# Move the retention head-norm's inverse square root and shift from the vector engine to GpSimd in the sample attention and retention phase

A Trainium2 kernel in raw Bass, reviewed for correctness before it was run.

## The reference

~~~python
import jax, jax.numpy as jnp
from jax import lax
import numpy as np
D_MODEL = 1024
BATCH = 1
SEQ = 2048
DEPTH = 1
DEC_BATCH = 8
DEC_SEQ = 1
PAST_LEN = 16384
PAGE_SIZE = 128
HEAD_DIM = 128
RET_HEADS = 4
RET_W = RET_HEADS * HEAD_DIM
MLA_HEADS = 4
MLA_NOPE = 128
MLA_ROPE = 64
MLA_V = 128
MLA_W = MLA_HEADS * MLA_V
Q_LORA = 384
KV_LORA = 256
MEM_HEADS = 4
MEM_W = MEM_HEADS * HEAD_DIM
N_MEM = 256
D_MIX = RET_W + MLA_W + MEM_W
RET_CHUNK = 128
Q_BLOCK = 128
ROPE_BASE = 10000.0
EPS = 1e-6
MLA_SCALE = (MLA_NOPE + MLA_ROPE) ** -0.5
MEM_SCALE = HEAD_DIM ** -0.5
IN_SIZES = (RET_W, RET_W, RET_W, Q_LORA, KV_LORA, MLA_ROPE, MEM_W, D_MIX)
D_IN = RET_W * 3 + Q_LORA + KV_LORA + MLA_ROPE + MEM_W + D_MIX
kernel_name = 'hybrid_retention_mla_memory_step'
def _split_cols(z, sizes):
    out, o = [], 0
    for s in sizes:
        out.append(z[..., o:o + s])
        o += s
    return out
def rms_norm(x, g):
    xf = x.astype(jnp.float32)
    y = xf * lax.rsqrt(jnp.mean(xf * xf, axis=-1, keepdims=True) + EPS)
    return (y * g.astype(jnp.float32)).astype(x.dtype)
def rope(x, pos):
    d = x.shape[-1]
    inv = ROPE_BASE ** (-jnp.arange(0, d, 2, dtype=jnp.float32) / d)
    ang = pos.astype(jnp.float32)[:, None] * inv[None, :]
    if x.ndim == 4:
        ang = ang[:, None, :]
    c = jnp.cos(ang).astype(x.dtype)
    s = jnp.sin(ang).astype(x.dtype)
    x1, x2 = x[..., : d // 2], x[..., d // 2:]
    return jnp.concatenate([x1 * c - x2 * s, x2 * c + x1 * s], axis=-1)
def retention(q, k, v, state0):
    B, T, H, dk = q.shape
    dv = v.shape[-1]
    chunk = RET_CHUNK if T % RET_CHUNK == 0 else T
    n = T // chunk
    f32 = jnp.float32
    log_g = jnp.log1p(-jnp.exp2(-5.0 - jnp.arange(H, dtype=f32)))
    idx = jnp.arange(chunk, dtype=f32)
    diff = idx[:, None] - idx[None, :]
    intra = jnp.where(diff[None] >= 0, jnp.exp(jnp.maximum(diff, 0.0)[None] * log_g[:, None, None]), 0.0)
    q_dec = jnp.exp((idx[:, None] + 1.0) * log_g[None, :])
    k_dec = jnp.exp((chunk - 1.0 - idx)[:, None] * log_g[None, :])
    s_dec = jnp.exp(chunk * log_g)
    def to_chunks(a):
        return a.astype(f32).reshape(B, n, chunk, H, a.shape[-1]).transpose(1, 0, 2, 3, 4)
    def step(S, inp):
        qb, kb, vb = inp
        sc = jnp.einsum('bihd,bjhd->bhij', qb, kb) * intra[None]
        o = (jnp.einsum('bhij,bjhe->bihe', sc, vb)
             + jnp.einsum('bihd,bhde->bihe', qb * q_dec[None, :, :, None], S))
        S = S * s_dec[None, :, None, None] + jnp.einsum('bjhd,bjhe->bhde', kb * k_dec[None, :, :, None], vb)
        return S, o
    S, o = lax.scan(step, state0.astype(f32), (to_chunks(q), to_chunks(k), to_chunks(v)))
    o = o.transpose(1, 0, 2, 3, 4).reshape(B, T, H, dv)
    return o.astype(v.dtype), S.astype(state0.dtype)
def head_norm(o, g):
    B, T, H, dv = o.shape
    of = o.astype(jnp.float32)
    mu = jnp.mean(of, axis=-1, keepdims=True)
    var = jnp.mean((of - mu) ** 2, axis=-1, keepdims=True)
    y = ((of - mu) * lax.rsqrt(var + EPS)).reshape(B, T, H * dv)
    return (y * g.astype(jnp.float32)).astype(o.dtype)
def project(h, pos, norm_g, w_in, qnorm_g, w_uq, w_uk, kvnorm_g):
    B, T, _ = h.shape
    z = rms_norm(h, norm_g) @ w_in
    rq, rk, rv, cq, ckv, kpe, mq, gate = _split_cols(z, IN_SIZES)
    rq = rope(rq.reshape(B, T, RET_HEADS, HEAD_DIM), pos)
    rk = rope(rk.reshape(B, T, RET_HEADS, HEAD_DIM), pos) * (HEAD_DIM ** -0.5)
    rv = rv.reshape(B, T, RET_HEADS, HEAD_DIM)
    q = jnp.einsum('btc,chd->bthd', rms_norm(cq, qnorm_g), w_uq)
    q_nope = q[..., :MLA_NOPE]
    q_pe = rope(q[..., MLA_NOPE:], pos)
    q_lat = jnp.einsum('bthd,chd->bthc', q_nope, w_uk)
    ckv = rms_norm(ckv, kvnorm_g)
    kpe = rope(kpe, pos)
    mq = mq.reshape(B, T, MEM_HEADS, HEAD_DIM)
    return rq, rk, rv, q_lat, q_pe, ckv, kpe, mq, gate
def mla_prompt(q_lat, q_pe, ckv, kpe):
    B, S, H, C = q_lat.shape
    nb = S // Q_BLOCK
    qlb = q_lat.reshape(B, nb, Q_BLOCK, H, C).transpose(1, 0, 2, 3, 4)
    qpb = q_pe.reshape(B, nb, Q_BLOCK, H, MLA_ROPE).transpose(1, 0, 2, 3, 4)
    kpos = jnp.arange(S)
    def blk(args):
        ql, qp, i = args
        s = jnp.einsum('bqhc,bkc->bhqk', ql, ckv) + jnp.einsum('bqhr,bkr->bhqk', qp, kpe)
        qpos = i * Q_BLOCK + jnp.arange(Q_BLOCK)
        s = jnp.where(kpos[None, :] <= qpos[:, None], s.astype(jnp.float32) * MLA_SCALE, -jnp.inf)
        p = jax.nn.softmax(s, axis=-1).astype(ckv.dtype)
        return jnp.einsum('bhqk,bkc->bqhc', p, ckv)
    o = lax.map(blk, (qlb, qpb, jnp.arange(nb)))
    return o.transpose(1, 0, 2, 3, 4).reshape(B, S, H, C)
def mla_sample(q_lat, q_pe, ckv_new, kpe_new, pool_ckv, pool_kpe, page_table):
    DB, T, H, C = q_lat.shape
    ckv_past = pool_ckv[page_table].reshape(DB, -1, KV_LORA)
    kpe_past = pool_kpe[page_table].reshape(DB, -1, MLA_ROPE)
    P = ckv_past.shape[1]
    s_past = jnp.einsum('bqhc,bkc->bhqk', q_lat, ckv_past) + jnp.einsum('bqhr,bkr->bhqk', q_pe, kpe_past)
    s_new = jnp.einsum('bqhc,bkc->bhqk', q_lat, ckv_new) + jnp.einsum('bqhr,bkr->bhqk', q_pe, kpe_new)
    causal = jnp.tril(jnp.ones((T, T), dtype=bool))
    s_new = jnp.where(causal, s_new.astype(jnp.float32) * MLA_SCALE, -jnp.inf)
    s = jnp.concatenate([s_past.astype(jnp.float32) * MLA_SCALE, s_new], axis=-1)
    p = jax.nn.softmax(s, axis=-1).astype(ckv_new.dtype)
    return (jnp.einsum('bhqk,bkc->bqhc', p[..., :P], ckv_past)
            + jnp.einsum('bhqk,bkc->bqhc', p[..., P:], ckv_new))
def mem_kv(mem, mem_norm_g, w_mem_kv):
    B, M, _ = mem.shape
    kv = rms_norm(mem, mem_norm_g) @ w_mem_kv
    k = kv[..., :MEM_W].reshape(B, M, MEM_HEADS, HEAD_DIM)
    v = kv[..., MEM_W:].reshape(B, M, MEM_HEADS, HEAD_DIM)
    return k, v
def mem_attend(q, mk, mv):
    B, T = q.shape[:2]
    s = jnp.einsum('bthd,bmhd->bhtm', q, mk).astype(jnp.float32) * MEM_SCALE
    p = jax.nn.softmax(s, axis=-1).astype(mv.dtype)
    return jnp.einsum('bhtm,bmhd->bthd', p, mv).reshape(B, T, MEM_W)
def merge(h, ret_o, mla_lat, mem_o, gate, ret_gn_g, w_uv, w_out):
    B, T, _ = h.shape
    ret = head_norm(ret_o, ret_gn_g)
    mla = jnp.einsum('bthc,chd->bthd', mla_lat, w_uv).reshape(B, T, MLA_W)
    cat = jnp.concatenate([ret, mla, mem_o], axis=-1) * jax.nn.silu(gate)
    return h + cat @ w_out
def setup_inputs(seed: int = 0) -> dict:
    key = jax.random.key(seed)
    ks = jax.random.split(key, 24)
    f32 = jnp.float32
    N_PAGES = PAST_LEN // PAGE_SIZE
    n_used = DEC_BATCH * N_PAGES
    N_PHYS = n_used + n_used // 4
    nrm = lambda k, shape, scale: jax.random.normal(k, shape, f32) * scale
    gain = lambda k, shape: 1.0 + 0.02 * jax.random.normal(k, shape, f32)
    perm = jax.random.permutation(ks[6], N_PHYS)
    page_table = perm[:n_used].reshape(DEC_BATCH, N_PAGES).astype(jnp.int32)
    return {
        'x_prompt': nrm(ks[0], (BATCH, SEQ, D_MODEL), 1.0),
        'x_sample': nrm(ks[1], (DEC_BATCH, DEC_SEQ, D_MODEL), 1.0),
        'mem_prompt': nrm(ks[2], (BATCH, N_MEM, D_MODEL), 1.0),
        'cache_ckv': nrm(ks[3], (DEPTH, N_PHYS, PAGE_SIZE, KV_LORA), 1.0),
        'cache_kpe': nrm(ks[4], (DEPTH, N_PHYS, PAGE_SIZE, MLA_ROPE), 1.0),
        'page_table': page_table,
        'state_ret': nrm(ks[5], (DEPTH, DEC_BATCH, RET_HEADS, HEAD_DIM, HEAD_DIM), 0.1),
        'cache_mem_k': nrm(ks[7], (DEPTH, DEC_BATCH, N_MEM, MEM_HEADS, HEAD_DIM), 1.0),
        'cache_mem_v': nrm(ks[8], (DEPTH, DEC_BATCH, N_MEM, MEM_HEADS, HEAD_DIM), 1.0),
        'norm_g': gain(ks[9], (DEPTH, D_MODEL)),
        'w_in': nrm(ks[10], (DEPTH, D_MODEL, D_IN), D_MODEL ** -0.5),
        'ret_gn_g': gain(ks[11], (DEPTH, RET_W)),
        'mla_qnorm_g': gain(ks[12], (DEPTH, Q_LORA)),
        'w_uq': nrm(ks[13], (DEPTH, Q_LORA, MLA_HEADS, MLA_NOPE + MLA_ROPE), Q_LORA ** -0.5),
        'w_uk': nrm(ks[14], (DEPTH, KV_LORA, MLA_HEADS, MLA_NOPE), KV_LORA ** -0.5),
        'mla_kvnorm_g': gain(ks[15], (DEPTH, KV_LORA)),
        'w_uv': nrm(ks[16], (DEPTH, KV_LORA, MLA_HEADS, MLA_V), KV_LORA ** -0.5),
        'mem_norm_g': gain(ks[17], (DEPTH, D_MODEL)),
        'w_mem_kv': nrm(ks[18], (DEPTH, D_MODEL, 2 * MEM_W), D_MODEL ** -0.5),
        'w_out': nrm(ks[19], (DEPTH, D_MIX, D_MODEL), D_MIX ** -0.5),
        'final_norm_g': gain(ks[20], (D_MODEL,)),
    }
def reference(x_prompt, x_sample, mem_prompt, cache_ckv, cache_kpe, page_table, state_ret, cache_mem_k, cache_mem_v,
              norm_g, w_in, ret_gn_g, mla_qnorm_g, w_uq, w_uk, mla_kvnorm_g, w_uv, mem_norm_g, w_mem_kv, w_out,
              final_norm_g):
    T_p = x_prompt.shape[1]
    T_s = x_sample.shape[1]
    pos_p = jnp.arange(T_p, dtype=jnp.int32)
    pos_s = PAST_LEN + jnp.arange(T_s, dtype=jnp.int32)
    hp, hs = x_prompt, x_sample
    ckv_p_l, kpe_p_l, ret_p_l, mk_p_l, mv_p_l = [], [], [], [], []
    ckv_s_l, kpe_s_l, ret_s_l = [], [], []
    for l in range(DEPTH):
        rq, rk, rv, q_lat, q_pe, ckv, kpe, mq, gate = project(
            hp, pos_p, norm_g[l], w_in[l], mla_qnorm_g[l], w_uq[l], w_uk[l], mla_kvnorm_g[l])
        state0 = jnp.zeros((hp.shape[0], RET_HEADS, HEAD_DIM, HEAD_DIM), dtype=hp.dtype)
        ret_o, ret_state = retention(rq, rk, rv, state0)
        mla_lat = mla_prompt(q_lat, q_pe, ckv, kpe)
        mk, mv = mem_kv(mem_prompt, mem_norm_g[l], w_mem_kv[l])
        mem_o = mem_attend(mq, mk, mv)
        hp = merge(hp, ret_o, mla_lat, mem_o, gate, ret_gn_g[l], w_uv[l], w_out[l])
        ckv_p_l.append(ckv); kpe_p_l.append(kpe); ret_p_l.append(ret_state); mk_p_l.append(mk); mv_p_l.append(mv)
        rq, rk, rv, q_lat, q_pe, ckv, kpe, mq, gate = project(
            hs, pos_s, norm_g[l], w_in[l], mla_qnorm_g[l], w_uq[l], w_uk[l], mla_kvnorm_g[l])
        ret_o, ret_state = retention(rq, rk, rv, state_ret[l])
        mla_lat = mla_sample(q_lat, q_pe, ckv, kpe, cache_ckv[l], cache_kpe[l], page_table)
        mem_o = mem_attend(mq, cache_mem_k[l], cache_mem_v[l])
        hs = merge(hs, ret_o, mla_lat, mem_o, gate, ret_gn_g[l], w_uv[l], w_out[l])
        ckv_s_l.append(ckv); kpe_s_l.append(kpe); ret_s_l.append(ret_state)
    y_prompt = rms_norm(hp, final_norm_g)
    y_sample = rms_norm(hs, final_norm_g)
    return (y_prompt, y_sample,
            jnp.stack(ckv_p_l), jnp.stack(kpe_p_l), jnp.stack(ret_p_l), jnp.stack(mk_p_l), jnp.stack(mv_p_l),
            jnp.stack(ckv_s_l), jnp.stack(kpe_s_l), jnp.stack(ret_s_l))
_drawn_inputs = setup_inputs
def setup_inputs(seed=0):
    import zlib
    import numpy as np
    out = dict(_drawn_inputs(seed))
    spreads = {}
    factors = {'cache_ckv': 8.0,
     'cache_kpe': 8.0,
     'ret_gn_g': 71.991,
     'mla_qnorm_g': 8.0,
     'mla_kvnorm_g': 8.994,
     'mem_norm_g': 23.714,
     'final_norm_g': 25.174,
     'cache_mem_k': 7.934,
     'cache_mem_v': 6.682}
    for name, (base, spread) in spreads.items():
        noise = np.random.default_rng([zlib.crc32(name.encode()), seed]).standard_normal(out[name].shape)
        drawn = base * np.exp(spread * noise) if base else spread * noise
        out[name] = __import__('jax').numpy.asarray(drawn.astype(out[name].dtype))
    for name, factor in factors.items():
        out[name] = (out[name] * factor).astype(out[name].dtype)
    return out
~~~

## The kernel before

This version passed the check below.

Parts that the change does not touch are left out, as marked.

~~~python
from contextlib import ExitStack
import numpy as np
import concourse.bass as bass
from concourse import mybir
F32 = mybir.dt.float32
F32R = mybir.dt.float32r
I32 = mybir.dt.int32
ALU = mybir.AluOpType
ACT = mybir.ActivationFunctionType
AX_X = mybir.AxisListType.X
RMAX = bass.bass_isa.ReduceOp.max
P = 128
D = 1024
SEQ = 2048
DEC = 8
PAST = 16384
PAGE = 128
HEADS = 4
HD = 128
ROPE = 64
QL = 384
KVL = 256
NMEM = 256
MIX = 3 * HEADS * HD
W3 = HEADS * HD
NAT = 3 * W3 + QL + KVL + ROPE
TRN = W3 + MIX
D_IN = NAT + TRN
KD = D // P
BLOCKS = SEQ // P
EPS = 1e-6
MLA_SCALE = float((HD + ROPE) ** -0.5)
MEM_SCALE = float(HD ** -0.5)
O_RQ, O_RK, O_RV, O_CQ, O_CKV, O_KPE, O_MQ, O_GATE = 0, 512, 1024, 1536, 1920, 2176, 2240, 2752
# ... lines 35 to 40 left out
class Room:
# ... lines 42 to 44 left out
    def sb(self, name, shape, dt=F32):
        return self.ctx.enter_context(self.nc.sbuf_tensor(f"{self.tag}_{name}", shape, dt))
    def ps(self, name, shape, dt=F32):
        return self.ctx.enter_context(self.nc.psum_tensor(f"{self.tag}_{name}", shape, dt))
    def sem(self, name):
        self.sems.append(self.nc.alloc_semaphore(f"{self.tag}_{name}"))
# ... lines 51 to 73 left out
SW = 2 * P
QUAD = 4
STRIPES = ([("N", O_CQ + c, min(SW, O_MQ - O_CQ - c)) for c in range(0, O_MQ - O_CQ, SW)]
           + [("R", O_RQ + c, SW) for c in range(0, 2 * W3, SW)]
           + [("N", O_RV + c, SW) for c in range(0, W3, SW)] + [("T", NAT + c, SW) for c in range(0, TRN, SW)])
MEM_STRIPES = 2 * W3 // SW
MEM_TILES = 2 * MEM_STRIPES
KEY_TILES = HEADS // 2
EARLY = MEM_TILES + KEY_TILES
HALF = KD // 2
PAIRS = 2 + BLOCKS // 2
SAMPLE = 2 + BLOCKS
ROWS_AT = (11, 14)
# ... lines 87 to 108 left out
def project(nc, t):
    with ExitStack() as ctx:
# ... lines 111 to 123 left out
        with ExitStack() as early:
            def first(name, shape, dt=F32):
                return early.enter_context(nc.sbuf_tensor(f"pn_{name}", shape, dt))
# ... lines 127 to 162 left out
        TURNS = 2 * SAMPLE + 1
# ... lines 164 to 571 left out
BATCHES = BLOCKS // BATCH4
WIDE = BATCH4 * P
STAGES = 7
BANKS = 8
TURNS_OF = ("ckv0", "ckv1", "kp", "cq0", "cq1", "cq2")
PRODUCTS = tuple(f"{k}{n}" for k in "kvq" for n in range(HEADS)) + ("pe0", "pe0s", "pe1", "pe1s")
TURN_AFTER = 10
LAST_PRODUCTS = [k for k in PRODUCTS if k[0] in "kv"] + [k for k in PRODUCTS if k[0] == "p"] + [k for k in PRODUCTS if k[0] == "q"]
# ... lines 580 to 617 left out
class Begin:
    def __init__(self, nc, ctx, early):
        def sb(to, name, shape, dt=F32R):
            return to.enter_context(nc.sbuf_tensor(f"begin_{name}", shape, dt))
# ... lines 622 to 625 left out
        self.arrived, self.second = [nc.alloc_semaphore(f"begin_{n}") for n in ("arrived", "second")]
        self.st_out = [nc.alloc_semaphore(f"begin_st_out{j}") for j in range(STAGES)]
        self.landed = []
        self.sems = [self.arrived, self.second] + self.st_out
    def take(self, nc, early):
        self.keys1, self.query1, self.q_rot1, self.value0, self.value1 = [
            early.enter_context(nc.sbuf_tensor(f"begin_{n}", [P, 2, WIDE], F32R)) for n in ("keys1", "query1", "q_rot1", "value0", "value1")]
def prompt_latent_prepare(nc, t, begin, early):
    with ExitStack() as ctx:
        r = Room(nc, ctx, "lp")
        with ExitStack() as latents:
            zc = latents.enter_context(nc.sbuf_tensor("lp_zc", [P, 2, BATCH4, QL + KVL + ROPE], F32))
# ... lines 638 to 684 left out
        with nc.Block() as block:
# ... lines 686 to 770 left out
            def _(act):
# ... lines 772 to 779 left out
                def high_part(g):
# ... lines 781 to 794 left out
                    elif what == "turn":
                        if i >= 2:
                            act.wait_ge(mm_ok, index["prod", i - 2, "pe1s"] + 1)
                        act.copy(xT[:, i % 2, 0, part(k), :], ps[:, g % BANKS, :]).then_inc(act_ok, 1)
                    else:
# ... lines 800 to 820 left out
            def _(dve):
                link = linker(dve, chain)
                def root(i):
                    dve.wait_ge(sq_ok, squared(i + 1))
                    v = stat[:, 0, :, :].rearrange("p a x -> p (a x)")
# ... lines 826 to 834 left out
                def norm(i, n):
                    j = i % 2
                    if n == 0:
                        if i >= 1:
                            dve.wait_ge(mm_ok, index["turn", i - 1, "cq2"] + 1)
                        if i >= 2:
                            dve.wait_ge(new_out[j], 32 * (i // 2))
# ... lines 842 to 923 left out
            def _(pe):
                THREE = ((0, 0), (1, 0), (0, 1))
# ... lines 926 to 943 left out
                def product(g):
                    _, i, k = tiles[g]
                    j = i % 2
                    if k == "k0":
                        pe.wait_ge(dve_ok, low[index["turn", i, "ckv1"]])
                        pe.wait_ge(w_lo, 1)
                    if k == "v0":
                        pe.wait_ge(w_lo, 2)
                    if k in ("q0", "pe0"):
                        pe.wait_ge(dve_ok, low[index["turn", i, "cq2"]])
                    if k == "q0":
                        pe.wait_ge(w_lo, 3)
# ... lines 956 to 982 left out
CHUNK = 4
AHEAD = 2
ROWS = AHEAD + 1
RING = 4
PAIR = 2 * P
PAIRS_Q = BLOCKS // 2
class Ahead:
    def __init__(self, nc, ctx):
        def sb(name, shape, dt=F32R):
            return ctx.enter_context(nc.sbuf_tensor(f"ahead_{name}", shape, dt))
# ... lines 993 to 996 left out
        self.w_in = [nc.alloc_semaphore(f"ahead_w_in{c}") for c in range(3)]
        self.gate_in, self.cat_in, self.w_hi, self.w_ok, self.silu_ok, self.gated_ok, self.hi_ok, self.lo_ok = [
            nc.alloc_semaphore(f"ahead_{n}") for n in "gate_in cat_in w_hi w_ok silu_ok gated_ok hi_ok lo_ok".split()]
        self.cat_out = [nc.alloc_semaphore(f"ahead_cat_out{j}") for j in range(2)]
        self.sems = self.w_in + self.cat_out + [self.gate_in, self.cat_in, self.w_hi, self.w_ok, self.silu_ok, self.gated_ok, self.hi_ok, self.lo_ok]
JC = MIX // P
AHEAD_COLS = 5 * 2 * D + 4 * MIX
def prompt_latent_attention(nc, t, begin, early, last):
    with ExitStack() as ctx:
        r = Room(nc, ctx, "la")
        r.sems.extend(begin.sems)
        def of_head(name, b, j):
            return (early if b == 0 else ctx).enter_context(nc.sbuf_tensor(f"la_{name}{b}_{j}", [P, 2, WIDE], F32R))
# ... lines 1010 to 1083 left out
        LAST = (HEADS - 1) * PAIRS_Q
        w_rows = t["w_out"].rearrange("a (j p) n -> p (a j) n", p=P)
        gate0 = ahead.gate[:, :, :]
        U = len(units)
        W_HIGH = [(U - 5, 0), (U - 5, 2), (U - 4, 0), (U - 4, 2)]
        W_LOW = [(U - 5, 2), (U - 4, 0), (U - 4, 2), (U - 4, 4)]
        SILU = [(U - 3, 4), (U - 2, 0), (U - 2, 2)]
        GATED = [(U - 2, 0), (U - 2, 2), (U - 2, 4)]
        CAT_HIGH = [(U - 2, 4), (U - 2, 6), (U - 1, 0)]
        CAT_LOW = [(U - 2, 6), (U - 1, 0), (U - 1, 2)]
# ... lines 1094 to 1097 left out
        with nc.Block() as block:
            @block.sync
            def _(sp):
                for u, (h, p) in enumerate(units):
# ... lines 1102 to 1104 left out
                    if u == LAST:
                        sp.wait_ge(pv_ps, first_group[LAST])
                        for c in range(3):
                            sp.dma_start(ahead.raw[c][:, :, :], w_rows[:, 2 * c:2 * c + 2, :]).then_inc(ahead.w_in[c], 16)
# ... lines 1109 to 1113 left out
            def _(pool):
                for h in range(HEADS):
                    b = h % 2
                    if h >= 2:
                        pool.wait_ge(pv_ps, first_group[(h - 1) * PAIRS_Q])
                    for j in range(BATCHES):
                        cols = slice(j * WIDE, (j + 1) * WIDE)
# ... lines 1121 to 1135 left out
            def _(dve):
# ... lines 1137 to 1147 left out
                def bias(u, q):
                    s, n = u % ROWS, len(chunks(u, q))
                    dve.wait_ge(s_ok, first_chunk[u][q] + n)
                    link(dve.reduce_max(soft[:, s, q, 0:1], chunk_max[:, s, q, 0:n], AX_X))
                    dve.tensor_scalar(soft[:, s, q, 1:2], soft[:, s, q, 0:1], -MLA_SCALE, None, ALU.mult).then_inc(bias_ok, 1)
                def normalise(u, q):
                    s = u % ROWS
                    n = (2 * units[u][1] + q + 1) * P
                    dve.wait_ge(exp_ok, 2 * u + q + 1)
                    link(dve.reciprocal(soft[:, s, q, 3:4], soft[:, s, q, 2:3]))
                    dve.tensor_scalar(row[:, s, q, 0:n], row[:, s, q, 0:n], soft[:, s, q, 3:4], None, ALU.mult).then_inc(row_ok, 1)
# ... lines 1159 to 1192 left out
            def _(act):
                def exp(u, q):
                    s = u % ROWS
                    n = (2 * units[u][1] + q + 1) * P
                    act.wait_ge(bias_ok, 2 * u + q + 1)
                    act.activation(row[:, s, q, 0:n], row[:, s, q, 0:n], ACT.Exp, bias=soft[:, s, q, 1:2], scale=MLA_SCALE,
                                   accum_out=soft[:, s, q, 2:3]).then_inc(exp_ok, 1)
                def high_part(u, g):
                    n = first_group[u] + g
                    w = width(u, g)
                    act.wait_ge(pT_ps, n + 1)
                    if n >= RING:
                        act.wait_ge(pv_ps, n - RING + 1)
                    act.copy(ph[:, n % RING, 0:w], ps_p[:, n % RING, 0:w]).then_inc(ph_ok, 1)
                for what, u, n in order():
# ... lines 1208 to 1224 left out
                    elif what == "cat":
                        act.wait_ge(pv_ps, first_group[u + 1])
                        if u >= 2:
                            act.wait_ge(cat_out[u % 2], 16 * (u // 2))
                        act.copy(cat[:, u % 2, :], ps_o[:, 0:PAIR]).then_inc(cat_ok, 1)
            @block.tensor
            def _(pe):
                arrived = set()
                def score(u, q, n):
                    h, p = units[u]
                    b = h % 2
                    for j in range(p // 2 + 1):
                        if (h, j) not in arrived:
# ... lines 1238 to 1242 left out
                            else:
                                pe.wait_ge(in_[b][j], 64 * (h // 2 + ((b, j) not in there)))
                            if h == 0 and j >= 1:
                                pe.wait_ge(kp_in[j], 16)
# ... lines 1247 to 1274 left out
                def values(u, g):
# ... lines 1276 to 1280 left out
                    if ("v", h, g // 2) not in arrived:
# ... lines 1282 to 1284 left out
                        else:
                            pe.wait_ge(v_in[b][g // 2], 16 * (h // 2 + ((b, g // 2) not in there)))
                    pe.wait_ge(pl_ok, n + 1)
                    for x in range(2):
# ... lines 1289 to 1296 left out
                        mm = pe.matmul(out, xv[:, 1, of], ph[:, n % RING, cols], start=False, stop=end)
                    mm.then_inc(pv_ps, 1)
                for what, u, n in order():
                    if what == "score":
# ... lines 1301 to 1308 left out
def merge(nc, t, ahead, ident, h):
    with ExitStack() as ctx:
# ... lines 1311 to 1349 left out
        SAMPLE_AT = {4: (0, 1), 6: (2,), 8: (3,), 10: (4,), JC: (5,)}
        with nc.Block() as block:
# ... lines 1352 to 1404 left out
            def _(dve):
                for m in (gated_ok, lo_ok, h_ok, y_ok):
                    m.start(dve)
                STEPS = 2 + 11
# ... lines 1409 to 1539 left out
GP = 16
TPP = PAGE * GP // P
STEPS = DEC * PAST // (PAGE * GP)
SUB = P // GP
VW = KVL + 2
QUADS = 4
TQ = TPP // QUADS
QR = P // QUADS
SETS = DEC // QUADS
PER_SET = STEPS // SETS
PAGES_SEEN = GP // QUADS
CH = (KVL + ROPE) // QR
ROWS_Q = QUADS * HEADS
DEEP = 4
STRIDE = STEPS // BLOCKS
PIECES = ((0, 4), (4, 8), (8, 10))
def gather(pool, t, index, g, nat, kp, sem):
    where = bass.IndirectOffsetOnAxis(ap=index[:, g:g + 1], axis=0)
    pool.indirect_dma_start(out=nat[:, :, :].rearrange("p t c -> p (t c)"), out_offset=None,
# ... lines 1559 to 1561 left out
def sample_attention_and_retention(nc, t, keep):
    with ExitStack() as ctx:
# ... lines 1564 to 1589 left out
        ps_o = r.ps("ps_o", [P, 512])
        (late_in, acc_clear, acc_in, chain, t_ok, s_ps, low_ok, exp_ok,
         p_ps, p_ok, pv_ps, acc_ok, fin_dve, fin_pe, fin_act, out) = [
            r.sem(n) for n in ("late_in acc_clear acc_in chain t_ok s_ps low_ok exp_ok "
                               "p_ps p_ok pv_ps acc_ok fin_dve fin_pe fin_act out").split()]
        nat_in = [r.sem(f"nat_in{k}") for k in range(DEEP)]
        m = Room(nc, ctx, "rm")
        z = m.sb("z", [P, 2, 3 * W3])
        mq = m.sb("mq", [P, 2, HEADS, P])
        mkT = m.sb("mkT", [P, HEADS, NMEM])
        mv = m.sb("mv", [P, 2, W3])
        mask = m.sb("mask", [P, HEADS, P])
        gain = m.sb("gain", [P, HEADS])
        qT = m.sb("qT", [P, HEADS, P])
        kT = m.sb("kT", [P, HEADS, P])
        scT = m.sb("scT", [P, HEADS, P])
        state = m.sb("state", [P, HEADS, HD])
        stats = m.sb("stats", [P, HEADS, 6])
        mean_var = m.sb("mean_var", [P, HEADS, 2])
        var = m.sb("var", [P, HEADS])
        root = m.sb("root", [P, HEADS])
        tmp = m.sb("tmp", [P, HEADS])
        shift = m.sb("shift", [P, HEADS])
        normed = m.sb("normed", [P, HEADS, HD])
        bias = m.sb("bias", [P, HEADS])
        m_total = m.sb("total", [P, HEADS])
        m_inv = m.sb("inv", [P, HEADS])
        m_probs = m.sb("probs", [P, HEADS, NMEM])
        probsT = m.sb("probsT", [P, HEADS, 2, P])
        cat_r = m.sb("cat_r", [P, HEADS, P])
        cat_m = m.sb("cat_m", [P, HEADS, P])
        bank_a = m.ps("bank_a", [P, HEADS, P])
        bank_b = m.ps("bank_b", [P, HEADS, P])
        bank_m = m.ps("bank_m", [P, HEADS, NMEM])
        bank_c = bank_m[:, 0:2, :].rearrange("p a (c q) -> p (a c) q", c=2)
        (m_consts, qT_ps, kT_ps, mem_ps, st_ps, sc_ps, out_ps, pT_ps, pv_ps_m, rT_ps, qT_ok, kT_ok,
         bias_ok, exp_ok_m, scT_ok, inv_ok, pn_ok, state_ok, root_ok, pT_ok, cat_m_ok, normed_ok, cat_r_ok, state_out) = [
            m.sem(n) for n in ("consts qT_ps kT_ps mem_ps st_ps sc_ps out_ps pT_ps pv_ps rT_ps qT_ok kT_ok "
                               "bias_ok exp_ok scT_ok inv_ok pn_ok state_ok root_ok pT_ok cat_m_ok normed_ok cat_r_ok "
                               "state_out").split()]
        z_in = [m.sem(f"z_in{j}") for j in range(2)]
        gain_in = m.sem("gain_in")
        cat_r_out, cat_m_out = m.sem("cat_r_out"), m.sem("cat_m_out")
        S_DEC = [float(np.float32((1.0 - 2.0 ** (-5.0 - h)) ** P)) for h in range(HEADS)]
        M_CONSTS = 4
        def begun(g, after):
            b, rest = divmod(g - 1 - after, STRIDE)
            return b if rest == 0 and 0 <= b < BLOCKS else None
        with nc.Block() as block:
            @block.sync
            def _(sp):
                def load(b):
                    if b >= 2:
                        sp.wait_ge(out_ps, b - 1)
                        sp.wait_ge(st_ps, b - 1)
                        sp.wait_ge(mem_ps, b - 1)
                        sp.wait_ge(qT_ps, b - 1)
                        sp.wait_ge(kT_ps, b - 1)
                    j, rows = b % 2, slice(b * P, (b + 1) * P)
                    sp.dma_start(z[:, j, :], t["s_zn"][rows, 0:3 * W3]).then_inc(z_in[j], 16)
                    sp.dma_start(mq[:, j, :, :], t["s_zt"][0:W3, rows].rearrange("(h p) q -> p h q", p=P)).then_inc(z_in[j], 16)
                def store(b):
                    sp.wait_ge(cat_m_ok, b + 1)
                    sp.dma_start(t["s_cat"][b, :, 2 * W3:], cat_m[:, :, :].rearrange("p h q -> p (h q)")).then_inc(cat_m_out, 16)
                    sp.wait_ge(cat_r_ok, b + 1)
                    sp.dma_start(t["s_cat"][b, :, 0:W3], cat_r[:, :, :].rearrange("p h q -> p (h q)")).then_inc(cat_r_out, 16)
                load(0)
# ... lines 1657 to 1664 left out
                    sp.dma_start(to, of).then_inc(m_consts, 16)
                load(1)
                for to, of in ((fold[:, :, :].rearrange("p u n -> p (u n)"), t["c_fold"]),
                               (w_uv[:, :, :], t["w_uv"].rearrange("a (c p) h d -> p (a c) (h d)", p=P))):
                    sp.dma_start(to, of).then_inc(late_in, 16)
                sp.dma_start(gain[:, :], t["ret_gn_g"].rearrange("a (h d) -> d (a h)", d=HD), allow_slow_non_contiguous=True)\
                  .then_inc(gain_in, 16)
                for b in range(BLOCKS):
                    if b + 2 < BLOCKS:
                        load(b + 2)
                    store(b)
                sp.wait_ge(state_ok, BLOCKS)
                sp.dma_start(t["new_ret_p"].rearrange("a b h d e -> d (a b h) e"), state[:, :, :]).then_inc(state_out, 16)
                sp.wait_ge(state_out, 16)
                sp.wait_ge(cat_m_out, 16 * BLOCKS)
                sp.wait_ge(cat_r_out, 16 * BLOCKS)
                sp.wait_ge(fin_dve, 5)
                sp.dma_start(t["s_cats"][:, HEADS * DEC:2 * HEADS * DEC], cats[:, :, :].rearrange("p h b -> p (h b)")).then_inc(out, 16)
                sp.wait_ge(out, 16)
            @block.gpsimd
            def _(pool):
                for g in range(1, STEPS):
                    if g == 3:
                        pool.wait_ge(z_in[0], 32)
                    if g >= DEEP:
                        pool.wait_ge(pv_ps, g - DEEP + 1)
                    gather(pool, t, index, g, nat[g % DEEP], kp[g % DEEP], nat_in[g % DEEP])
            @block.vector
            def _(dve):
                link = linker(dve, chain)
                dve.memset(acc[:, :, :].rearrange("p b n -> p (b n)"), 0.0).then_inc(acc_clear, 1)
                dve.memset(ps_o[:, :], 0.0)
                dve.memset(none[:, :], 0.0)
                def turn(g, n):
                    k, s = g % DEEP, g % 2
                    a, z = PIECES[n]
                    if n == 0:
                        if g == 0:
                            dve.wait_ge(keep.rows_in, 32)
                        else:
                            dve.wait_ge(nat_in[k], 32 * (g // DEEP + (k > 0)))
                        if g >= 2:
                            dve.wait_ge(s_ps, g - 1)
                    of = nat[k][:, :, a * QR:z * QR] if n < 2 else kp[k][:, :, :]
                    dve.transpose(turned[:, s, a:z, :, :].rearrange("p c x q -> p x c q"),
                                  of.rearrange("p x (c q) -> p x c q", q=QR)).then_inc(t_ok, 1)
                def new_low(g):
                    u, s = g // PER_SET, g % 2
# ... lines 1713 to 1718 left out
                def add_up(g):
                    u, s = g // PER_SET, g % 2
                    dve.wait_ge(exp_ok, g + 1)
                    if g == 0:
                        dve.wait_ge(acc_in, 16 * QUADS)
                    else:
                        dve.wait_ge(acc_ok, g)
                    dve.scalar_tensor_tensor(acc[:, u, KVL:KVL + 1], acc[:, u, KVL:KVL + 1], ratio[:, s:s + 1], total[:, s:s + 1],
                                             ALU.mult, ALU.add)
                    dve.wait_ge(pv_ps, g + 1)
                    dve.scalar_tensor_tensor(acc[:, u, 0:KVL], acc[:, u, 0:KVL], ratio[:, s:s + 1], ps_o[:, 0:KVL],
                                             ALU.mult, ALU.add).then_inc(acc_ok, 1)
                def memory_top(b):
                    dve.wait_ge(mem_ps, b + 1)
                    if b >= 1:
                        dve.wait_ge(exp_ok_m, b)
                    dve.tensor_reduce(bias[:, :], bank_m[:, :, :], AX_X, ALU.min).then_inc(bias_ok, 1)
                def mask_scores(b):
                    if b == 0:
                        dve.wait_ge(m_consts, 16 * M_CONSTS)
                    dve.wait_ge(sc_ps, b + 1)
                    dve.tensor_tensor(scT[:, :, :], bank_a[:, :, :], mask[:, :, :], ALU.mult).then_inc(scT_ok, 1)
                def invert_total(b):
                    dve.wait_ge(exp_ok_m, b + 1)
                    if b >= 1:
                        dve.wait_ge(pn_ok, b)
                    dve.reciprocal(m_inv[:, :], m_total[:, :]).then_inc(inv_ok, 1)
                def new_state(b):
                    dve.wait_ge(out_ps, b + 1)
                    dve.wait_ge(st_ps, b + 1)
                    for h in range(HEADS):
                        last = dve.scalar_tensor_tensor(state[:, h, :], state[:, h, :], S_DEC[h], bank_b[:, h, :], ALU.mult, ALU.add)
                    last.then_inc(state_ok, 1)
                def head_statistics(b):
                    for h in range(HEADS):
                        last = dve.bn_stats(stats[:, h, :], bank_c[:, h, :])
                    link(last)
                    for h in range(HEADS):
                        last = dve.bn_aggr(mean_var[:, h, :], stats[:, h, :])
                    link(last)
                    link(dve.tensor_scalar(var[:, :], mean_var[:, :, 1], EPS, None, ALU.add))
                def head_roots(b):
                    if b >= 1:
                        dve.wait_ge(normed_ok, b)
                    inverse_root(dve, link, var[:, :], root[:, :], tmp[:, :])
                    dve.scalar_tensor_tensor(shift[:, :], mean_var[:, :, 0], -1.0, root[:, :], ALU.mult, ALU.mult)\
                       .then_inc(root_ok, 1)
                for g in range(STEPS + 2):
                    if g < STEPS:
                        turn(g, 0)
                    if 1 <= g <= STEPS:
                        new_low(g - 1)
                    if begun(g, 2) is not None:
                        invert_total(begun(g, 2))
                    if g < STEPS:
                        turn(g, 1)
                    if g >= 2:
                        add_up(g - 2)
                    if begun(g, 1) is not None:
                        memory_top(begun(g, 1))
                    if begun(g, 2) is not None:
                        mask_scores(begun(g, 2))
                    if begun(g, 3) is not None:
                        new_state(begun(g, 3))
                        head_statistics(begun(g, 3))
                    if g < STEPS:
                        turn(g, 2)
                    if begun(g, 3) is not None:
                        head_roots(begun(g, 3))
                dve.wait_ge(acc_ok, STEPS)
                dve.tensor_copy(last_low[:, :], low[:, 0, :]).then_inc(fin_dve, 1)
                dve.wait_ge(fin_pe, 1)
                lowT = ps_s[0:SETS, 0, 0:P]
                link(dve.tensor_reduce(lowest[:, :], lowT.rearrange("u (j n) -> u n j", j=QUADS), AX_X, ALU.min))
                dve.tensor_tensor(below[:, :, :], lowest[:, :].unsqueeze(1).to_broadcast([SETS, QUADS, QR]),
                                  lowT.rearrange("u (j n) -> u j n", j=QUADS), ALU.subtract).then_inc(fin_dve, 1)
                dve.wait_ge(fin_pe, 2)
                link(dve.tensor_copy(weight[:, :], ps_s[:, 1, 0:SETS]))
                dve.tensor_tensor(acc[:, :, :], acc[:, :, :], weight[:, :].unsqueeze(2).to_broadcast([P, SETS, VW]), ALU.mult)\
                   .then_inc(fin_dve, 1)
                dve.wait_ge(fin_pe, 3)
                folded = bank_a[0:DEC * HEADS, :, :].rearrange("p h q -> p (h q)")
                link(dve.reciprocal(inv[:, :], folded[:, KVL:KVL + 1]))
                dve.tensor_scalar(lat[:, :], folded[:, 0:KVL], inv[:, :], None, ALU.mult).then_inc(fin_dve, 1)
                dve.wait_ge(fin_pe, 4)
                dve.tensor_copy(latT[:, :, :, :].rearrange("p c b h -> p (c b h)"), ps_p[:, 0:2 * DEC * HEADS]).then_inc(fin_act, 1)
                dve.wait_ge(fin_pe, 5)
                dve.tensor_copy(cats[:, :, :].rearrange("p h b -> p (h b)"), ps_s[:, 0, 0:HEADS * DEC]).then_inc(fin_dve, 1)
            @block.scalar
            def _(act):
                def exp(g):
# ... lines 1810 to 1815 left out
                    act.activation(probs[:, s, :], ps_s[:, s, 0:TQ * QR], ACT.Exp, bias=low[:, 1 - s, u:u + 1], scale=1.0,
                                   accum_out=total[:, s:s + 1]).then_inc(exp_ok, 1)
                def copy_probs(g):
                    s = g % 2
                    act.wait_ge(p_ps, g + 1)
                    if g >= 2:
                        act.wait_ge(pv_ps, g - 1)
                    act.copy(p_turned[:, s, :, :, :].rearrange("p x j n -> p (x j n)"), ps_p[:, 0:TQ * QUADS * ROWS_Q])\
                       .then_inc(p_ok, 1)
# ... lines 1825 to 1834 left out
                def memory_exp(b):
                    act.wait_ge(bias_ok, b + 1)
                    if b >= 1:
                        act.wait_ge(pT_ps, 2 * b)
                        act.wait_ge(inv_ok, b)
                    for h in range(HEADS):
                        last = act.activation(m_probs[:, h, :], bank_m[:, h, :], ACT.Exp, bias=bias[:, h:h + 1], scale=-1.0,
                                              accum_out=m_total[:, h:h + 1])
                    last.then_inc(exp_ok_m, 1)
                def memory_share(b):
                    act.wait_ge(inv_ok, b + 1)
                    act.wait_ge(exp_ok_m, b + 1)
                    for h in range(HEADS):
                        last = act.activation(m_probs[:, h, :], m_probs[:, h, :], ACT.Copy, scale=m_inv[:, h:h + 1])
                    last.then_inc(pn_ok, 1)
                def memory_turned(b, n):
                    act.wait_ge(pT_ps, 2 * b + n + 1)
                    if b >= 1:
                        act.wait_ge(pv_ps_m, b)
                    act.copy(probsT[:, 2 * n:2 * n + 2, :, :].rearrange("p h m q -> p (h m q)"),
                             bank_m[:, 2:4, :].rearrange("p h m -> p (h m)")).then_inc(pT_ok, 1)
                def memory_out(b):
                    act.wait_ge(pv_ps_m, b + 1)
                    if b >= 1:
                        act.wait_ge(cat_m_out, 16 * b)
                    act.copy(cat_m[:, :, :], bank_a[:, :, :]).then_inc(cat_m_ok, 1)
                def normalise(b):
                    act.wait_ge(root_ok, b + 1)
                    if b >= 1:
                        act.wait_ge(rT_ps, b)
                    for h in range(HEADS):
                        last = act.activation(normed[:, h, :], bank_c[:, h, :], ACT.Identity, bias=shift[:, h:h + 1],
                                              scale=root[:, h:h + 1])
                    last.then_inc(normed_ok, 1)
                def retention_out(b):
                    act.wait_ge(rT_ps, b + 1)
# ... lines 1871 to 1874 left out
                    for h in range(HEADS):
                        last = act.activation(cat_r[:, h, :], bank_b[:, h, :], ACT.Copy, scale=gain[:, h:h + 1])
                    last.then_inc(cat_r_ok, 1)
                for g in range(STEPS + 2):
                    if 1 <= g <= STEPS:
# ... lines 1880 to 1900 left out
            def _(pe):
                def scores(g, n):
# ... lines 1903 to 1905 left out
                    if n == 0 and g >= 2:
                        pe.wait_ge(exp_ok, g - 1)
                    for c in range(a, z):
                        for j in range(QUADS):
# ... lines 1910 to 1914 left out
                def pull_probs(g):
                    s = g % 2
                    pe.wait_ge(exp_ok, g + 1)
                    if g >= 1:
                        pe.wait_ge(p_ok, g)
# ... lines 1920 to 1924 left out
                def values(g):
# ... lines 1926 to 1929 left out
                    for x in range(TQ):
                        for j in range(QUADS):
                            mm = pe.matmul(ps_o[j * QR:j * QR + ROWS_Q, 0:KVL], p_turned[:, s, x, j, :],
                                           nat[g % DEEP][:, TQ * j + x, :], start=(x == 0), stop=(x == TQ - 1))
                    mm.then_inc(pv_ps, 1)
                def turn_queries_keys(b):
                    pe.wait_ge(z_in[b % 2], (b // 2 + 1) * 32)
                    if b >= 1:
                        pe.wait_ge(cat_m_ok, b)
                        pe.wait_ge(cat_r_ok, b)
                    for h in range(HEADS):
                        mm = pe.transpose(bank_a[:, h, :], z[:, b % 2, h * HD:(h + 1) * HD], ident[:, :])
# ... lines 1942 to 1945 left out
                def memory_scores(b):
# ... lines 1947 to 1949 left out
                    if b >= 1:
                        pe.wait_ge(pT_ok, 2 * b)
                        pe.wait_ge(normed_ok, b)
                    for h in range(HEADS):
                        mm = pe.matmul(bank_m[:, h, :], mq[:, b % 2, h, :], mkT[:, h, :], start=True, stop=True)
# ... lines 1955 to 1966 left out
                def retention_values(b):
                    pe.wait_ge(scT_ok, b + 1)
                    pe.wait_ge(exp_ok_m, b + 1)
                    if b >= 1:
                        pe.wait_ge(state_ok, b)
                    for h in range(HEADS):
                        pe.matmul(bank_c[:, h, :], scT[:, h, :], z[:, b % 2, 2 * W3 + h * HD:2 * W3 + (h + 1) * HD],
# ... lines 1974 to 1976 left out
                def turn_memory(b, n):
                    pe.wait_ge(pn_ok, b + 1)
                    if n == 1:
                        pe.wait_ge(pT_ok, 2 * b + 1)
                    halves = bank_m[:, 2:4, :].rearrange("p h (m q) -> p h m q", m=2)
                    for h in range(2):
# ... lines 1983 to 1985 left out
                def memory_values(b):
                    pe.wait_ge(pT_ok, 2 * b + 2)
                    for h in range(HEADS):
                        for n in range(2):
# ... lines 1990 to 1992 left out
                def turn_retention(b):
                    pe.wait_ge(normed_ok, b + 1)
                    pe.wait_ge(state_ok, b + 1)
                    for h in range(HEADS):
                        mm = pe.transpose(bank_b[:, h, :], normed[:, h, :], ident[:, :])
# ... lines 1998 to 2046 left out
MT = NMEM // P
ROWS_Z = 32
class Keep:
    def __init__(self, nc, ctx):
        def sb(name, shape, dt=F32):
            return ctx.enter_context(nc.sbuf_tensor(f"keep_{name}", shape, dt))
# ... lines 2053 to 2059 left out
        self.rows_in = nc.alloc_semaphore("keep_rows_in")
def sample_prepare(nc, t, keep):
    with ExitStack() as ctx:
# ... lines 2063 to 2127 left out
        G = [float(1.0 - 2.0 ** (-5.0 - h)) for h in range(HEADS)]
        W = HEADS * DEC
        FIRST = 4
        with nc.Block() as block:
# ... lines 2132 to 2194 left out
            def _(dve):
# ... lines 2196 to 2274 left out
                dve.wait_ge(index_ps, 1)
                dve.tensor_copy(pagesT[:, :], bank[6][0:GP, 0:STEPS]).then_inc(pages_ok, 1)
                memory_scores(3)
                new_state(4)
                dve.wait_ge(index_ps, 2)
                dve.tensor_scalar(index[:, :], bank[6][:, P:P + STEPS], float(SUB), sub[:, :], ALU.mult, ALU.add).then_inc(pages_ok, 1)
                new_state(5)
                dve.wait_ge(mk_in, 16)
# ... lines 2283 to 2289 left out
                link(dve.reduce_max(soft[:, 0:1], bank[7][0:W, 0:NMEM], AX_X))
                dve.tensor_scalar(soft[:, 1:2], soft[:, 0:1], -MEM_SCALE, None, ALU.mult).then_inc(bias_ok, 1)
                dve.wait_ge(exp_ok, 1)
                link(dve.reciprocal(soft[:, 3:4], soft[:, 2:3]))
                dve.tensor_scalar(pm[:, :], pm[:, :], soft[:, 3:4], None, ALU.mult).then_inc(pm_ok, 1)
# ... lines 2295 to 2304 left out
            def _(act):
# ... lines 2306 to 2346 left out
                last.then_inc(ret_ok, 1)
                act.wait_ge(bias_ok, 1)
                act.activation(pm[:, :], bank[7][0:W, 0:NMEM], ACT.Exp, bias=soft[:, 1:2], scale=MEM_SCALE,
                               accum_out=soft[:, 2:3]).then_inc(exp_ok, 1)
                act.wait_ge(pmT_ps, 1)
                act.wait_ge(zeros, 7)
# ... lines 2353 to 2360 left out
            def _(pe):
# ... lines 2362 to 2441 left out
                pe.wait_ge(pages_ok, 1)
                pe.transpose(bank[6][0:GP, 0:STEPS], pages_f[:, :], ident[0:STEPS, 0:STEPS]).then_inc(index_ps, 1)
                outer(3)
                spread(3)
                outer(4)
                pe.wait_ge(pages_ok, 2)
                pe.matmul(bank[6][:, P:P + STEPS], steps[:, :], pagesT[:, :], start=True, stop=True).then_inc(index_ps, 1)
                outer(5)
                spread(4)
# ... lines 2451 to 2486 left out
def shape_tables():
# ... lines 2488 to 2505 left out
    tables = {
        "c_ident": np.eye(P),
        "c_rotT": np.stack([np.tile(turned[:, 0:ROPE].T, (2, 1)), np.tile(turned[:, ROPE:].T, (2, 1))], axis=1),
# ... lines 2509 to 2525 left out
INPUTS = ("x_prompt", "x_sample", "mem_prompt", "cache_ckv", "cache_kpe", "page_table", "state_ret", "cache_mem_k",
          "cache_mem_v", "norm_g", "w_in", "ret_gn_g", "mla_qnorm_g", "w_uq", "w_uk", "mla_kvnorm_g", "w_uv",
          "mem_norm_g", "w_mem_kv", "w_out", "final_norm_g")
OUTPUTS = (("y_prompt", (1, SEQ, D)), ("y_sample", (DEC, 1, D)), ("new_ckv_p", (1, 1, SEQ, KVL)),
# ... lines 2530 to 2532 left out
PARTS = (("s_k", (HEADS, P, 2, SEQ)), ("s_qn", (HEADS, P, 2, SEQ)), ("s_v", (HEADS, P, 2, SEQ)), ("s_qp", (HEADS * ROPE, 2, SEQ)),
         ("s_kp", (P, SEQ)))
SCRATCH = (("s_mkT", (P, HEADS * NMEM)), ("s_zn", (SEQ, NAT)), ("s_zt", (TRN, SEQ)),
           ("s_zs", (DEC, D_IN)), ("s_cat", (BLOCKS, P, MIX)), ("s_cats", (P, MIX // P * DEC)),
           ("s_acc", (1, DEC * VW)))
def build(nc, arrays):
    t = {name: nc.dram_tensor(name, shape, dt, kind="ExternalInput").ap() for name, (shape, dt) in arrays.items()}
    t.update((name, nc.dram_tensor(name, shape, F32, kind="ExternalOutput").ap()) for name, shape in OUTPUTS)
    t.update((name, nc.dram_tensor(name, shape, F32, kind="Internal").ap()) for name, shape in SCRATCH + PARTS)
# ... lines 2542 to 2561 left out
~~~

## The change

The phase that interleaves paged sample attention with prompt retention keeps the vector engine busy, so the small head-norm tail is moved to GpSimd. The vector engine still forms mean and variance and signals `var_ok`. GpSimd then raises the variance to -0.5 with a tensor of exponents, negates the mean, multiplies the two into `shift` and signals `root_ok` for ScalarE. The GpSimd loop runs a few trips past the last gather, and the head-norm work sits two trips behind the gather index so that gathers stay ahead.

~~~diff
--- before.py
+++ after.py
@@ -1607,9 +1607,10 @@
         stats = m.sb("stats", [P, HEADS, 6])
         mean_var = m.sb("mean_var", [P, HEADS, 2])
         var = m.sb("var", [P, HEADS])
         root = m.sb("root", [P, HEADS])
-        tmp = m.sb("tmp", [P, HEADS])
+        half = m.sb("half", [P, HEADS])
+        negative = m.sb("negative", [P, HEADS])
         shift = m.sb("shift", [P, HEADS])
         normed = m.sb("normed", [P, HEADS, HD])
         bias = m.sb("bias", [P, HEADS])
         m_total = m.sb("total", [P, HEADS])
@@ -1622,11 +1623,12 @@
         bank_b = m.ps("bank_b", [P, HEADS, P])
         bank_m = m.ps("bank_m", [P, HEADS, NMEM])
         bank_c = bank_m[:, 0:2, :].rearrange("p a (c q) -> p (a c) q", c=2)
         (m_consts, qT_ps, kT_ps, mem_ps, st_ps, sc_ps, out_ps, pT_ps, pv_ps_m, rT_ps, qT_ok, kT_ok,
-         bias_ok, exp_ok_m, scT_ok, inv_ok, pn_ok, state_ok, root_ok, pT_ok, cat_m_ok, normed_ok, cat_r_ok, state_out) = [
+         bias_ok, exp_ok_m, scT_ok, inv_ok, pn_ok, state_ok, var_ok, power_ok, root_ok, pT_ok, cat_m_ok, normed_ok, cat_r_ok,
+         state_out) = [
             m.sem(n) for n in ("consts qT_ps kT_ps mem_ps st_ps sc_ps out_ps pT_ps pv_ps rT_ps qT_ok kT_ok "
-                               "bias_ok exp_ok scT_ok inv_ok pn_ok state_ok root_ok pT_ok cat_m_ok normed_ok cat_r_ok "
+                               "bias_ok exp_ok scT_ok inv_ok pn_ok state_ok var_ok power_ok root_ok pT_ok cat_m_ok normed_ok cat_r_ok "
                                "state_out").split()]
         z_in = [m.sem(f"z_in{j}") for j in range(2)]
         gain_in = m.sem("gain_in")
         cat_r_out, cat_m_out = m.sem("cat_r_out"), m.sem("cat_m_out")
@@ -1682,14 +1684,27 @@
                 sp.dma_start(t["s_cats"][:, HEADS * DEC:2 * HEADS * DEC], cats[:, :, :].rearrange("p h b -> p (h b)")).then_inc(out, 16)
                 sp.wait_ge(out, 16)
             @block.gpsimd
             def _(pool):
-                for g in range(1, STEPS):
+                def head_roots(b):
+                    pool.wait_ge(power_ok, 1 + 2 * b)
+                    pool.wait_ge(var_ok, b + 1)
+                    if b >= 1:
+                        pool.wait_ge(normed_ok, b)
+                    pool.tensor_tensor(root[:, :], var[:, :], half[:, :], ALU.pow).then_inc(power_ok, 1)
+                    pool.tensor_scalar(negative[:, :], mean_var[:, :, 0], -1.0, 1.0, ALU.mult, ALU.mult).then_inc(power_ok, 1)
+                    pool.wait_ge(power_ok, 2 * b + 3)
+                    pool.tensor_tensor(shift[:, :], negative[:, :], root[:, :], ALU.mult).then_inc(root_ok, 1)
+                pool.memset(half[:, :], -0.5).then_inc(power_ok, 1)
+                for g in range(1, STEPS + DEEP):
                     if g == 3:
                         pool.wait_ge(z_in[0], 32)
-                    if g >= DEEP:
-                        pool.wait_ge(pv_ps, g - DEEP + 1)
-                    gather(pool, t, index, g, nat[g % DEEP], kp[g % DEEP], nat_in[g % DEEP])
+                    if g < STEPS:
+                        if g >= DEEP:
+                            pool.wait_ge(pv_ps, g - DEEP + 1)
+                        gather(pool, t, index, g, nat[g % DEEP], kp[g % DEEP], nat_in[g % DEEP])
+                    if begun(g - 2, 3) is not None:
+                        head_roots(begun(g - 2, 3))
             @block.vector
             def _(dve):
                 link = linker(dve, chain)
                 dve.memset(acc[:, :, :].rearrange("p b n -> p (b n)"), 0.0).then_inc(acc_clear, 1)
@@ -1749,21 +1764,17 @@
                     for h in range(HEADS):
                         last = dve.scalar_tensor_tensor(state[:, h, :], state[:, h, :], S_DEC[h], bank_b[:, h, :], ALU.mult, ALU.add)
                     last.then_inc(state_ok, 1)
                 def head_statistics(b):
+                    if b >= 1:
+                        dve.wait_ge(root_ok, b)
                     for h in range(HEADS):
                         last = dve.bn_stats(stats[:, h, :], bank_c[:, h, :])
                     link(last)
                     for h in range(HEADS):
                         last = dve.bn_aggr(mean_var[:, h, :], stats[:, h, :])
                     link(last)
-                    link(dve.tensor_scalar(var[:, :], mean_var[:, :, 1], EPS, None, ALU.add))
-                def head_roots(b):
-                    if b >= 1:
-                        dve.wait_ge(normed_ok, b)
-                    inverse_root(dve, link, var[:, :], root[:, :], tmp[:, :])
-                    dve.scalar_tensor_tensor(shift[:, :], mean_var[:, :, 0], -1.0, root[:, :], ALU.mult, ALU.mult)\
-                       .then_inc(root_ok, 1)
+                    dve.tensor_scalar(var[:, :], mean_var[:, :, 1], EPS, None, ALU.add).then_inc(var_ok, 1)
                 for g in range(STEPS + 2):
                     if g < STEPS:
                         turn(g, 0)
                     if 1 <= g <= STEPS:
@@ -1782,10 +1793,8 @@
                         new_state(begun(g, 3))
                         head_statistics(begun(g, 3))
                     if g < STEPS:
                         turn(g, 2)
-                    if begun(g, 3) is not None:
-                        head_roots(begun(g, 3))
                 dve.wait_ge(acc_ok, STEPS)
                 dve.tensor_copy(last_low[:, :], low[:, 0, :]).then_inc(fin_dve, 1)
                 dve.wait_ge(fin_pe, 1)
                 lowT = ps_s[0:SETS, 0, 0:P]
~~~

## The check

The check is the build for the chip, then a run in the instruction-level simulator with its race detector on. The run must end, and the outputs must be finite and agree with the reference within bounds. The ways it can end:

A. it passes
B. a data race: two accesses to the same memory (SBUF, PSUM or DRAM) that nothing orders, a PSUM bank conflict among them
C. a semaphore race: a wait that different increments can meet, or an increment or clear that is not ordered with a wait and can change what the wait sees
D. deadlock or hang: instructions wait on each other for ever, whether the build finds the cycle, the simulator stops, or the run times out
E. NaN or inf turns up in an output or on the way
F. wrong values: finite, but they differ from the reference by more than the check allows
G. a read of memory that was never written or still holds another tile's data, or an access out of bounds
H. the build refuses the kernel: no space, an operand or instruction that the hardware rules do not allow, or a check of the builder such as low-precision accumulation
I. the chip stops the program with an error

## The review, before the run

**Constants.** STEPS is 8·16384/(128·16) = 64, BLOCKS is 16, so STRIDE is 4. DEEP is 4.

**Trip coverage.**
- On VectorE, `begun(g, 3)` fires at g = 4, 8, …, 64, for b = 0..15.
- On GpSimd, `begun(g - 2, 3)` fires at g = 6, 10, …, 66, again for b = 0..15. `range(1, STEPS + DEEP)` ends at 67, so all sixteen are served.
- For g = 1 and 2 the divmod gives rest 3 and b = -1, so both return None.
- Gathers are still guarded by `if g < STEPS`.

**power_ok.** The memset gives 1, and each block adds 2 (pow and negate).
- The opening wait `1 + 2 * b` needs everything issued so far. So does the middle wait `2 * b + 3`.
- GpSimd is the only incrementer, so no other increment can satisfy either wait.
- `root`, `negative` and `half` therefore have real waits between GpSimd producer and GpSimd consumer.

**var and mean_var (VectorE to GpSimd).**
- `link(last)` after `bn_aggr` completes `mean_var` before the `var` instruction, and `var` increments `var_ok`.
- GpSimd waits `var_ok, b + 1`.
- For reuse, `head_statistics` now opens with `dve.wait_ge(root_ok, b)`. The shift multiply raises `root_ok` only after the wait on pow and negate, so both reads of block b-1 are finished.

**root and shift (GpSimd to ScalarE).**
- `normalise` waits `root_ok, b + 1`, which follows the completed pow and shift.
- Overwriting them waits `normed_ok, b`.
- The overwrite of `negative` against the previous shift read is closed by the same wait: ScalarE reached `normed_ok` b only after `root_ok` b.

**Waits VectorE lost.** It no longer waits `normed_ok` in `head_roots`. `memory_scores(b)` already waits `normed_ok, b` on TensorE, in the chain leading to `out_ps`, which `new_state` waits for. bank_c and bank_m keep their order. `root_ok` still implies that VectorE has read bank_c, through `var_ok`.

**Deadlock.** This needed the most working out, because gathers and head norms now share one in-order queue.
- Take block b at VectorE trip g = 4b+4. GpSimd reaches its head norm after gather g+2, which waits `pv_ps` ≥ g+2-4+1 = g-1.
- VectorE's own `add_up(g - 2)` waits `pv_ps` ≥ g-1 before the statistics, so GpSimd asks for nothing later.
- While GpSimd is blocked, gathers through g+2 are issued. VectorE at trip g needs only gather g.
- TensorE's work for `out_ps` cannot sit behind scores of trip g+1, because those need VectorE turns that come after the wait.
- The `normed_ok, b` wait asks what VectorE asked before. No cycle appears.

**Semaphore list.** `var_ok power_ok` sit between `state_ok` and `root_ok` in both the tuple and the string, so the unpacking matches. Two more semaphores in a phase with roughly fifty is small against the 256 on the core, of which some are reserved. Every final increment is waited for before the block ends.

**Space.** One 16-byte tile becomes two, 16 more bytes per partition before any padding. Only an exactly full SBUF would notice.

**Numerics.** `var` already includes EPS, so the base is positive. `pow(var, -0.5)` has base and exponent in the right order. The negation is exact, and `shift` equals -mean·root as before. `half` is written before its first read.

**Operand rules.** All GpSimd operands are in SBUF, [128, 4] fp32. The Trainium skill's PSUM page bars GpSimd from PSUM, and bank_c is still read only by VectorE and ScalarE here. `mean_var[:, :, 0]` steps 8 bytes, a legal stride.

**Least trusted place.** `pool.tensor_tensor(root[:, :], var[:, :], half[:, :], ALU.pow)` is the line to doubt. Nothing shown proves that the build accepts a power with a tensor exponent on GpSimd. The exponent tile, and the negation spelled with two multiplies, look like forms chosen for what that engine takes.

Chances: A 0.81, B 0.03, C 0.02, D 0.03, E 0.01, F 0.02, G 0.01, H 0.06, I 0.01.

Forecast: A

## The result

The version passed the check. It also gave the right result on a Trainium2 chip.

## Which parts matter

Each of these was run through the same check:

- the change without its part at lines 1686 to 1691 (from `for g in range(1, STEPS):`) of the kernel before: deadlocked ("DeadlockException: Deadlock detected! / simulate(): machine quiescent with 9 timeline(s) still parked — deadlock: /   core 0 I-10744: parked on SemWait { wait: SyncWait { sync_type: semaphore, id: 141, ant_name: Some("rm_root_ok"), wait_mode: sem_ge_imm, wait_value: Some(1), wait_reg: None }, receive_overhead_ns: 8 }")
- the change without its part at lines 1753 to 1753 (from `for h in range(HEADS):`) of the kernel before: passed the check

## Why

The change passes because each hand-off between VectorE, GpSimd and ScalarE has a completion semaphore behind it, and because GpSimd serves all sixteen blocks.

**Coverage of the blocks.** STEPS is 64, STRIDE is 4 and DEEP is 4. VectorE reaches `head_statistics(b)` on trip 4b+4. GpSimd reaches `head_roots(b)` on trip 4b+6, so the last one is trip 66. `for g in range(1, STEPS + DEEP):` ends at 67. Had it still ended at 63, block 15 would have had no `root_ok`, and ScalarE would have waited for a sixteenth increment that never came (not run). `if g < STEPS:` keeps the extra trips from gathering past the last index column.

**GpSimd is the only producer of `root_ok`.** The run without the GpSimd part decides this. In code order, ScalarE's `normalise(0)` holds `act.wait_ge(root_ok, b + 1)`, and the increment should come from `head_roots(0)` on GpSimd trip 6. That producer was absent and VectorE's old one was already deleted. The message shows a wait on `rm_root_ok` for 1. VectorE's `head_statistics(1)` waits for the same value, but VectorE stops earlier, at `memory_top(1)` at the latest: that needs `memory_scores(1)`, which needs `normed_ok` at 1, which comes from `normalise(0)`. So the parked waiter is most likely ScalarE's.

**Reuse of `mean_var` and `var`.** The new `dve.wait_ge(root_ok, b)` states this order directly, yet the run without it passed. An older chain carries the same order:
- `memory_scores(b)` waits `pe.wait_ge(normed_ok, b)`.
- `normed_ok` at b follows `normalise(b-1)`, which waited for `root_ok` at b.
- VectorE's own `dve.wait_ge(mem_ps, b + 1)` in `memory_top(b)` comes two trips before `head_statistics(b)`.

The wait is therefore a second guard. The same chain appears to make GpSimd's `pool.wait_ge(normed_ok, b)` redundant too, since `var_ok` at b+1 follows it; that was not run.

**Order inside GpSimd.** The memset brings `power_ok` to 1 and each block adds 2. `pool.wait_ge(power_ok, 2 * b + 3)` therefore requires both the power and the negation of block b. A wait of `2 * b + 2` could have been met while the negation was still open (not run).

**bank_c.** TensorE overwrites it after `normed_ok`. That implies `root_ok`, then `var_ok`, then finished `bn_stats` reads. The chain now passes through GpSimd but is unbroken.

**No cycle with the gathers.** Before `head_roots` of the block at VectorE trip g, GpSimd issues gather g+2 (none for the last block, whose trip is past the gathers), which waits `pv_ps` at g-1. VectorE's `add_up(g - 2)` waits for the same value ahead of its statistics, and trip g needs no gather past g.

**Numerics.** EPS keeps the base positive and the exponent is -0.5. The check and the chip both gave right values, and the build took `ALU.pow` on GpSimd.

The evidence does not settle which other single wait is necessary. The increments of `mem_ps` and `out_ps` stand in lines left out above.

## On a chip

The chip run gave the right result, so the GpSimd power and the hand-offs worked there, though one right result does not show that every timing is safe. The Trainium skill's GPSIMD Engine Reference says consecutive Pool instructions are no barrier between the cores and that a reader of another core's partitions needs a wait on the producer's semaphore; the code waits on `power_ok` before `shift` in any case.

## The review in hindsight

The forecast was right. The step that decided it was the deadlock count: gather g+2 asks for `pv_ps` at g-1, which VectorE's `add_up(g - 2)` already asks for before the statistics.

One detail was off. "For g = 1 and 2 the divmod gives rest 3 and b = -1" is wrong. `begun(g - 2, 3)` divides g-6 by 4, so g = 1 gives b = -2 with rest 3, and g = 2 gives b = -1 with rest 0. At g = 2 only the bound `0 <= b` returns None.

For reuse of `mean_var` and `var`, the review rested on "`head_statistics` now opens with `dve.wait_ge(root_ok, b)`". That step holds, but the run without that line passed, so the line is not the only thing that gives the order. The review had the reason in hand, since it cited `memory_scores(b)` waiting `normed_ok, b` under the waits VectorE lost, but did not carry that chain over to this buffer.

The doubt about `ALU.pow` with a tensor exponent on GpSimd was fair: nothing shown settled it before the run.

## What to carry to other kernels

When a stage moves to another engine, check that the new engine's loop serves every block, the trailing ones included. Here, leaving out the new producer ended in a deadlock on its semaphore. Follow the older chains as well as the new waits: a wait that looks essential can be a second guard, as the run without `dve.wait_ge(root_ok, b)` showed. On GpSimd, wait on the producer's completion semaphore wherever another core's partitions may be read, since program order does not order the cores.
